# A change to a kernel

A Trainium2 kernel in Tile. Each change is traced through the code before it is run; then its result is given, and at the end why.

## The reference

~~~python
import math
import jax, jax.numpy as jnp
from jax import lax
import numpy as np
D_MODEL = 1024
BATCH = 1
SEQ = 512
DEPTH = 1
D_CONV = 1024
CONV_K = 31
D_RNN = 1280
LRU_HEADS = 16
LRU_BLOCK = D_RNN // LRU_HEADS
LRU_CONV_K = 4
LRU_C = 8.0
D_FF = ((int(math.ceil(8 * D_MODEL / 3)) + 255) // 256) * 256
IN_SPLITS = (2 * D_CONV, D_RNN, D_RNN, D_MODEL, D_MODEL)
D_IN = sum(IN_SPLITS)
EPS = 1e-6
kernel_name = "hybrid_conformer_conv_rglru_gated_block"
def rmsnorm(x, g):
    xf = x.astype(jnp.float32)
    y = xf * lax.rsqrt(jnp.mean(xf * xf, axis=-1, keepdims=True) + EPS)
    return (y * g.astype(jnp.float32)).astype(x.dtype)
def layernorm(x, g, b):
    xf = x.astype(jnp.float32)
    mu = jnp.mean(xf, axis=-1, keepdims=True)
    xc = xf - mu
    var = jnp.mean(xc * xc, axis=-1, keepdims=True)
    y = xc * lax.rsqrt(var + EPS) * g.astype(jnp.float32) + b.astype(jnp.float32)
    return y.astype(x.dtype)
def causal_depthwise_conv(u, w, b):
    k, c = w.shape
    u_pad = jnp.pad(u, ((0, 0), (k - 1, 0), (0, 0)))
    y = lax.conv_general_dilated(
        u_pad, w[:, None, :].astype(u.dtype), window_strides=(1,), padding='VALID',
        dimension_numbers=('NWC', 'WIO', 'NWC'), feature_group_count=c)
    return y + b.astype(u.dtype)
def _linear_recurrence_combine(left, right):
    a1, b1 = left
    a2, b2 = right
    return a1 * a2, a2 * b1 + b2
def rg_lru(xb, wa, ba, wx, bx, lam):
    bsz, s, d = xb.shape
    xf = xb.astype(jnp.float32)
    xh = xf.reshape(bsz, s, LRU_HEADS, LRU_BLOCK)
    r = jax.nn.sigmoid(jnp.einsum('bshi,hij->bshj', xh, wa.astype(jnp.float32)).reshape(bsz, s, d)
                       + ba.astype(jnp.float32))
    i = jax.nn.sigmoid(jnp.einsum('bshi,hij->bshj', xh, wx.astype(jnp.float32)).reshape(bsz, s, d)
                       + bx.astype(jnp.float32))
    log_a = -LRU_C * r * jax.nn.softplus(-lam.astype(jnp.float32))
    a = jnp.exp(log_a)
    mult = jnp.sqrt(-jnp.expm1(2.0 * log_a))
    bterm = mult * (i * xf)
    _, h = lax.associative_scan(_linear_recurrence_combine, (a, bterm), axis=1)
    return h.astype(xb.dtype)
def setup_inputs(seed: int = 0) -> dict:
    key = jax.random.key(seed)
    ks = jax.random.split(key, 32)
    f32 = jnp.float32
    L = DEPTH
    def nrm(k, shape, fan_in, scale=1.0):
        return jax.random.normal(k, shape, f32) * (scale * fan_in ** -0.5)
    def small(k, shape, s=0.02):
        return jax.random.normal(k, shape, f32) * s
    x = jax.random.normal(ks[0], (BATCH, SEQ, D_MODEL), f32)
    a0 = jax.random.uniform(ks[16], (L, D_RNN), f32, 0.9, 0.999)
    lru_lambda = jnp.log(a0) - jnp.log1p(-a0)
    return {
        "x": x,
        "norm1_g": 1.0 + small(ks[1], (L, D_MODEL)),
        "w_in": nrm(ks[2], (L, D_MODEL, D_IN), D_MODEL),
        "b_in": small(ks[3], (L, D_IN)),
        "conv_dw_w": nrm(ks[4], (L, CONV_K, D_CONV), CONV_K),
        "conv_dw_b": small(ks[5], (L, D_CONV)),
        "conv_ln_g": 1.0 + small(ks[6], (L, D_CONV)),
        "conv_ln_b": small(ks[7], (L, D_CONV)),
        "conv_w_out": nrm(ks[8], (L, D_CONV, D_MODEL), D_CONV),
        "conv_b_out": small(ks[9], (L, D_MODEL)),
        "lru_conv_w": nrm(ks[10], (L, LRU_CONV_K, D_RNN), LRU_CONV_K),
        "lru_conv_b": small(ks[11], (L, D_RNN)),
        "lru_wa": nrm(ks[12], (L, LRU_HEADS, LRU_BLOCK, LRU_BLOCK), LRU_BLOCK),
        "lru_ba": small(ks[13], (L, D_RNN)),
        "lru_wx": nrm(ks[14], (L, LRU_HEADS, LRU_BLOCK, LRU_BLOCK), LRU_BLOCK),
        "lru_bx": small(ks[15], (L, D_RNN)),
        "lru_lambda": lru_lambda,
        "lru_w_out": nrm(ks[17], (L, D_RNN, D_MODEL), D_RNN),
        "w_mix_out": nrm(ks[18], (L, D_MODEL, D_MODEL), D_MODEL),
        "norm2_g": 1.0 + small(ks[19], (L, D_MODEL)),
        "ffn_w1": nrm(ks[20], (L, D_MODEL, D_FF), D_MODEL),
        "ffn_w3": nrm(ks[21], (L, D_MODEL, D_FF), D_MODEL),
        "ffn_w2": nrm(ks[22], (L, D_FF, D_MODEL), D_FF),
        "norm_f_g": 1.0 + small(ks[23], (D_MODEL,)),
    }
def reference(x, norm1_g, w_in, b_in, conv_dw_w, conv_dw_b, conv_ln_g, conv_ln_b,
              conv_w_out, conv_b_out, lru_conv_w, lru_conv_b, lru_wa, lru_ba, lru_wx,
              lru_bx, lru_lambda, lru_w_out, w_mix_out, norm2_g, ffn_w1, ffn_w3, ffn_w2,
              norm_f_g):
    split_idx = list(np.cumsum(IN_SPLITS)[:-1])
    for l in range(DEPTH):
        h = rmsnorm(x, norm1_g[l])
        z = h @ w_in[l] + b_in[l]
        z_glu, z_rx, z_rg, z_ga, z_gb = jnp.split(z, split_idx, axis=-1)
        u = z_glu[..., :D_CONV] * jax.nn.sigmoid(z_glu[..., D_CONV:])
        u = causal_depthwise_conv(u, conv_dw_w[l], conv_dw_b[l])
        u = jax.nn.silu(layernorm(u, conv_ln_g[l], conv_ln_b[l]))
        y_a = u @ conv_w_out[l] + conv_b_out[l]
        xb = causal_depthwise_conv(z_rx, lru_conv_w[l], lru_conv_b[l])
        hb = rg_lru(xb, lru_wa[l], lru_ba[l], lru_wx[l], lru_bx[l], lru_lambda[l])
        y_b = (hb * jax.nn.gelu(z_rg, approximate=True)) @ lru_w_out[l]
        m = jax.nn.sigmoid(z_ga) * y_a + jax.nn.sigmoid(z_gb) * y_b
        x = x + m @ w_mix_out[l]
        h = rmsnorm(x, norm2_g[l])
        x = x + (jax.nn.silu(h @ ffn_w1[l]) * (h @ ffn_w3[l])) @ ffn_w2[l]
    return rmsnorm(x, norm_f_g)
_drawn_inputs = setup_inputs
def setup_inputs(seed=0):
    import zlib
    import numpy as np
    out = dict(_drawn_inputs(seed))
    spreads = {}
    factors = {'norm1_g': 5.179,
     'b_in': 2.971,
     'conv_dw_b': 16.362,
     'conv_ln_g': 40.078,
     'conv_ln_b': 42.212,
     'conv_b_out': 30.379,
     'lru_conv_b': 11.073,
     'lru_ba': 41.321,
     'lru_bx': 35.742,
     'norm2_g': 16.303,
     'norm_f_g': 24.489}
    for name, (base, spread) in spreads.items():
        noise = np.random.default_rng([zlib.crc32(name.encode()), seed]).standard_normal(out[name].shape)
        drawn = base * np.exp(spread * noise) if base else spread * noise
        out[name] = __import__('jax').numpy.asarray(drawn.astype(out[name].dtype))
    for name, factor in factors.items():
        out[name] = (out[name] * factor).astype(out[name].dtype)
    return out
~~~

## The kernel

This version passes the check below. Parts that the changes do not touch are left out, as marked.

~~~python
from contextlib import ExitStack, nullcontext
import concourse.bass as bass
import concourse.tile as tile
from concourse import mybir
from concourse.masks import make_identity
from concourse._compat import with_exitstack
F32 = mybir.dt.float32
F32R = mybir.dt.float32r
AF = mybir.ActivationFunctionType
ALU = mybir.AluOpType
P = 128
T = 512
D = 1024
DC = 1024
DR = 1280
DF = 2816
KC = 31
KL = 4
EPS = 1e-6
LRU_C = 8.0
NH, HB = 16, 80
NT = T // P
ND = D // P
NR = DR // P
NF = DF // P
SLOTS, SHORT = 61, 5
RAW = 4
HL = 5
AHEAD = 4
WARM, WARM_LATER = 13, 5
PACK = HB // 2
ROWS_G = HB + PACK
MEAN_LAG, LAG = 9, 7
LANE_IN, LANE_OUT, XB_LAG, STEP_ROOM, LOAD_AHEAD, GATE_LAG = 3, 0, 1, 8.3, 2, 2
WIDE = 3
SEVEN = (1, 2, 3, 4, 5, 6, 7, 8, 9, 10)
BEGUN, BEGUN_LATER = (1, 2), (3,)
SUMS_AT, SUMS_EVERY, OUT_SUMS_EVERY = 3, 1, 2
MIX_LATE_LAG, LATE_LAG = 2, 8
KEPT = {2: 1, 3: 2, 4: 3, 5: 4, 6: 5, 7: 6, 8: 7, 9: 7, 10: 7}
ROWS = [
    ("norm1_g", 8), ("b_in", 52), ("conv_dw_b", 8), ("conv_ln_g", 8), ("conv_ln_b", 8),
    ("conv_b_out", 8), ("lru_conv_b", 10),
    ("lru_lambda", 10), ("norm2_g", 8), ("lru_conv_w", 40),
    ("conv_dw_w", 248),
]
def head_rows(h):
    c0, c1, out = HB * h, HB * h + HB, []
    while c0 < c1:
        n = min(c1, P * (c0 // P + 1)) - c0
        out.append((c0 // P, c0 % P, c0 - HB * h, n))
        c0 += n
    return out
@with_exitstack
def tile_block(ctx, tc, a, out):
    nc = tc.nc
    pool = lambda name, bufs, **k: ctx.enter_context(tc.tile_pool(name=name, bufs=bufs, **k))
# ... lines 58 to 63 left out
    def tiles(tag, bufs):
        p_ = pool(tag, bufs)
        return lambda name, dtype=F32: p_.tile([P, T], dtype, tag=tag, name=name)
    longt, shortt = tiles("long", SLOTS), tiles("short", SHORT)
    def pairt(name, dtype=F32R):
        return longt(f"{name}h", dtype), longt(f"{name}l", dtype)
    def bank(name):
        return psum.tile([P, T], F32, tag="mm", name=name)
    def bank2(name):
        return psum2.tile([P, T], F32, tag="cv", name=name)
    vec, act, pe, pool_e = nc.vector, nc.scalar, nc.tensor, nc.gpsimd
    add = lambda o, x, y: vec.tensor_tensor(out=o, in0=x, in1=y, op=ALU.add)
    newest = {}
    put_off = []
    def sub(eng, o, x, y):
        return eng.tensor_tensor(out=o, in0=x, in1=y, op=ALU.subtract)
    def split_to(h, l, full, eng, copy=act.copy):
        copy(h, full)
        if eng is None:
            put_off.append((l, full, h.bitcast(F32)))
            return h, l
        last = sub(eng, l, full, h.bitcast(F32))
        newest["sub" if eng is pool_e else "low"] = last.ins
        return h, l
    def first_parts(h, l, full):
        for cs in (slice(0, T), slice(T, 2 * T)):
            (pool_e.tensor_copy if cs.start else act.copy)(h[:, cs], full[:, cs])
            newest["sub"] = sub(pool_e, l[:, cs], full[:, cs], h[:, cs].bitcast(F32)).ins
        return h, l
    def copy_halves(h, full):
        act.copy(h[:, :T], full[:, :T])
        act.copy(h[:, T:], full[:, T:])
    def lows_put_off(behind):
        while put_off:
            with tc.issue_after(behind):
                sub(vec, *put_off.pop(0))
    def split(name, full, eng, p_=None, copy=act.copy):
        p_ = p_ or pairt(name)
        return split_to(*p_, full, eng, copy)
# ... lines 103 to 105 left out
    loaded_raw = {}
    def wchunk(key, src, kt, cols, where="hl", lo=pool_e, after=None):
        chunks.append((key, src, kt, cols, where, lo, after))
    def load_chunk(i):
        key, src, kt, cols = chunks[i][:4]
        raw = raws.tile([P, 1024], F32, tag="raw", name=f"raw_{key}")
        if i == 0:
            for k in range(0, kt, 4):
                nc.sync.dma_start(raw[:, k * cols : (k + 4) * cols].rearrange("p (k n) -> p k n", k=4), src[:, k : k + 4, :])
        elif callable(src):
            src(raw)
        else:
            newest["load"] = newest["any"] = nc.sync.dma_start(raw[:, : kt * cols].rearrange("p (k n) -> p k n", k=kt), src).ins
        loaded_raw[i] = raw
    def emit_chunk():
        key, src, kt, cols, where, lo, after = chunks[emitted[0]]
# ... lines 122 to 127 left out
        if where == "gate":
            hl = hls.tile([P, 2, 1024], F32R, tag="hl", name=f"hl_{key}")
# ... lines 130 to 132 left out
        elif where == "hl":
            hl = hls.tile([P, 2, 1024], F32R, tag="hl", name=f"hl_{key}")
            if emitted[0] == 1:
                h, l = first_parts(hl[:, 0, :n], hl[:, 1, :n], rv)
            else:
                h, l = split_to(hl[:, 0, :n], hl[:, 1, :n], rv, lo, act.copy if emitted[0] > 2 else copy_halves)
            held[key] = (h.rearrange("p (k n) -> p k n", k=kt), l.rearrange("p (k n) -> p k n", k=kt))
        else:
            held[key] = [
                split_to(longt(f"{key}h{i}", F32R), longt(f"{key}l{i}", F32R), rv[:, i * T : (i + 1) * T], lo)
                for i in range(2)
            ]
    def emit_to(n):
        while emitted[0] < min(len(chunks), n):
            emit_chunk()
    def weights(key, ahead=AHEAD):
        i = next(i for i, c in enumerate(chunks) if c[0] == key)
        emit_to(i + 1 + ahead)
        newest["at"] = i
        return held.pop(key)
    w_in = a["w_in"][0].rearrange("(k p) n -> p k n", p=P)
    def w_in_chunk(m):
        wchunk(f"in{m}", w_in[:, :, m * P : (m + 1) * P], ND, P, lo=vec if len(chunks) == 1 else pool_e)
    GLU, RX, RG, GA, GB = 0, 16, 26, 36, 44
    gate_view = lambda v: v.rearrange("p (g e m n) -> p g e m n", g=2, e=2, m=2)
    def gate_chunk(q):
        def load(raw):
            v = gate_view(raw[:, :640])
            for g, name in enumerate(("lru_wa", "lru_wx")):
                w = a[name][0, 2 * q : 2 * q + 2]
                nc.sync.dma_start(v[PACK:ROWS_G, g, :, 0, :], w.rearrange("h r c -> r h c"))
                nc.sync.dma_start(v[:PACK, g].rearrange("p e m n -> p (e m) n"), w.rearrange("h (m r) c -> r (h m) c", m=2))
        def below(rv, h):
            x, y_ = (gate_view(v)[:ROWS_G] for v in (rv, h))
            act.copy(y_[:, :, :, 0, :], x[:, :, :, 0, :])
            sub(pool_e, y_[:, :, :, 1, :], x[:, :, :, 0, :], y_[:, :, :, 0, :].bitcast(F32))
            newest["sub"] = pool_e.tensor_copy(y_[:PACK, :, :, 1, :], x[:PACK, :, :, 1, :]).ins
        wchunk(f"gate{q}", load, 1, 640, where="gate", after=below)
    ORDER = """u0 u1 rx0 rx1 gb0 rx2 u2 gb1 h0 rx3 h1 h2 u3 rx4 h3 u4 h4 gb2 h5 rx5 h6 rg0 rx6 h7 u5 rx7 h8 gb3 rg1 rg2 rx8 h9 h10 rg3 gb4 u6 h11 rx9 h12 u7 h13 gb5 rg4 rg5 rg6 ga0 gb6 h14 ga1 gb7 ga2 rg7 h15 ga3 rg8 ga4 ga5 rg9 ga6 ga7""".split()
    ORDER = [(t.rstrip("0123456789"), int(t.lstrip("abcdefghijklmnopqrstuvwxyz"))) for t in ORDER]
    for kind, j in ORDER:
        if kind == "h":
            if j % 2 == 0:
                gate_chunk(j // 2)
        elif kind == "u":
            w_in_chunk(GLU + j)
            w_in_chunk(GLU + 8 + j)
        elif kind not in ("r", "g"):
            w_in_chunk({"rx": RX, "rg": RG, "gb": GB, "ga": GA}[kind] + j)
    lru_out = a["lru_w_out"][0].rearrange("(k p) n -> p k n", p=P)
    for j in range(8):
        for hf in range(2):
            wchunk(f"lo{j}_{hf}", lru_out[:, 5 * hf : 5 * hf + 5, j * P : (j + 1) * P], 5, P, lo=vec)
    conv_out = a["conv_w_out"][0].rearrange("(k p) n -> p k n", p=P)
    for j in [0, 4, 1, 5, 2, 6, 3, 7]:
        wchunk(f"co{j}", conv_out[:, :, j * P : (j + 1) * P], ND, P, lo=vec)
    dram = ctx.enter_context(tc.tile_pool(name="dram", bufs=1, space=bass.MemoryType.DRAM))
    IN_PLACE = ("t2", "t1", "t4", "t3")
    class Quartered:
        def __init__(self, name, w, kh, lo, parts=(), on_pool=(), put_off=()):
            self.name, self.w, self.kh = name, w, kh
            self.tile = lambda k, i: k + kh * i
            self.parts = {n: [None] * kh for n in parts}
            self.all_sums = {n: dram.tile([P, kh, T], F32, tag=f"{name}{n}", name=f"{name}{n}") for n in IN_PLACE if n not in parts}
            self.sums = {(n, k): v[:, k, :] for n, v in self.all_sums.items() for k in range(kh)}
            self.at = {}
            def quarter(n, k):
                if n[0] == "t":
                    return self.sums[n, k]
                i, h = int(n[1]) - 1, int(n[2]) - 1
                return w[:, self.tile(k, i), h * T : (h + 1) * T]
            def chunk(key, of):
                def load(raw_t):
                    for i, q in enumerate(of):
                        nc.sync.dma_start(raw_t[:, i * T : (i + 1) * T], quarter(*q))
                for i, q in enumerate(of):
                    self.at[q] = (f"{name}{key}", i)
                wchunk(f"{name}{key}", load, len(of), T, lo=None if key in put_off else pool_e if key in on_pool else lo)
            for p_ in (("b11", "t1", "b21"), ("t2", "t3", "b22"), ("t4",)):
                p_ = [n for n in p_ if n not in parts]
                for k in range(kh):
# ... lines 214 to 217 left out
        def order(self):
            return [self.tile(k, i) for k in range(self.kh) for i in range(2)]
        def get(self, k, *names, ahead=AHEAD):
            out = []
            for n in names:
                if n in self.parts:
                    out.append(self.parts[n][k])
                    continue
                key, i = self.at[n, k]
                if key not in self.loaded:
                    self.loaded[key] = weights(key, ahead)
                h, l = self.loaded[key]
                out.append((h[:, i, :], l[:, i, :]))
            return out
        loaded = {}
        def make_sums(self, k):
            q = [raws.tile([P, 1024], F32, tag="raw", name=f"{self.name}ws{k}_{i}") for i in range(2)]
            for i, v in enumerate(q):
                nc.sync.dma_start(v, self.w[:, self.tile(k, i), :])
            (q11, q12), (q21, q22) = ((v[:, :T], v[:, T:]) for v in q)
            add(q22, q22, q12)
            add(q12, q12, q11)
            add(q11, q22, q11)
            add(q21, q21, q11)
            for n, v in (("t1", q12), ("t2", q11), ("t3", q22), ("t4", q21)):
                if n in self.parts:
                    self.parts[n][k] = split(f"{self.name}{n}{k}", v, vec)
                else:
                    nc.sync.dma_start(self.sums[n, k], v)
    mixq = Quartered("mx", a["w_mix_out"][0].rearrange("(k p) n -> p k n", p=P), ND // 2, vec, ("t1", "t4"), put_off=("b22_2",))
    w1 = a["ffn_w1"][0].rearrange("(k p) n -> p k n", p=P)
    w3 = a["ffn_w3"][0].rearrange("(k p) n -> p k n", p=P)
    KF = NF // 2
    f_sums = {(n, i): dram.tile([P, 4, KF * P], F32, tag=f"fs{n}{i}", name=f"fs{n}{i}") for n in IN_PLACE for i in range(2)}
    f_cols = slice(min(SEVEN) * P, KF * P)
    def dram_sums(quarter, sums):
        b11, b12, b21, b22 = (quarter(i, h) for i in range(2) for h in range(2))
        t1, t2, t3, t4 = (sums[n] for n in ("t1", "t2", "t3", "t4"))
        copy = lambda o, x: pool_e.dma_start(o, x)
        plus = lambda o, x: pool_e.dma_start(o, x, accum_op=ALU.add)
        return [[(copy, t3, b12), (plus, t3, b22), (copy, t2, t3), (plus, t2, b11), (copy, t4, t2), (plus, t4, b21)], [(copy, t1, b11), (plus, t1, b12)]]
    def f_jobs():
        lists = []
        for c in range(4):
            for i, w_ in enumerate((w1, w3)):
                quarter = lambda q, h: w_[:, 4 * q + c, h * KF * P + f_cols.start : h * KF * P + f_cols.stop]
                lists += dram_sums(quarter, {n: f_sums[n, i][:, c, f_cols] for n in IN_PLACE})
        return lists
    def out_jobs():
        lists = []
        for k0 in range(0, KF, 3):
            k1 = min(k0 + 3, KF)
            quarter = lambda q, h: outq.w[:, q * KF + k0 : q * KF + k1, h * T : (h + 1) * T]
            lists += dram_sums(quarter, {n: v[:, k0:k1, :] for n, v in outq.all_sums.items()})
        return lists
    def in_turn(lists, width):
        lists = list(lists)
        active = []
        while lists or active:
            while lists and len(active) < width:
                active.append(lists.pop(0))
            for l in list(active):
                yield l.pop(0)
                if not l:
                    active.remove(l)
    def f_quarter(n, k, w_, c0, c1):
        c, j = 4 * (int(n[1]) - 1), k + KF * (int(n[2]) - 1)
        return w_[:, c + c0 : c + c1, j * P : (j + 1) * P]
    def f_both(n, k, lo=vec):
        def load(raw_t):
            for i, w_ in enumerate((w1, w3)):
                if n[0] == "b":
                    src = f_quarter(n, k, w_, 0, 4)
                else:
                    src = f_sums[n, i][:, :, k * P : (k + 1) * P]
                newest["any"] = nc.sync.dma_start(raw_t[:, i * T : (i + 1) * T].rearrange("p (k n) -> p k n", k=4), src).ins
        wchunk(f"f{n}_{k}", load, 8, P, lo=lo)
    def make_sums():
        f, o = in_turn(f_jobs(), 4), in_turn(out_jobs(), 4)
        n = 0
        for jobs, every in ((f, SUMS_EVERY), (o, OUT_SUMS_EVERY)):
            for eng, dst, src in jobs:
                while n < SUMS_AT or n % every:
                    n += 1
                    yield
                with tc.issue_after(newest["sub"]):
                    eng(dst, src)
                n += 1
                yield
    for k in BEGUN:
        for n in ("b11", "b21"):
            f_both(n, k, pool_e if (n, k) == ("b11", 2) else None if k == BEGUN[0] else vec)
    for k in BEGUN:
        f_both("t4", k, vec if k == BEGUN[0] else pool_e)
    for k in range(KF):
        if k in BEGUN + BEGUN_LATER:
            for n in ("b22", "t2", "t1", "t3"):
                f_both(n, k)
        elif k in SEVEN:
            for n in ("b11", "b21", "b22", "t2", "t1", "t3", "t4"):
                f_both(n, k)
        else:
            for j in (k, k + KF):
                wchunk(f"f1_{j}", w1[:, :, j * P : (j + 1) * P], ND, P, lo=vec if j else pool_e)
                wchunk(f"f3_{j}", w3[:, :, j * P : (j + 1) * P], ND, P, lo=vec)
            if k + 1 in SEVEN:
                for j in BEGUN_LATER:
                    for n in ("b11", "b21", "t4"):
                        f_both(n, j)
    outq = Quartered("o", a["ffn_w2"][0].rearrange("(k p) n -> p k n", p=P), NF // 2, vec, on_pool=("t4_6",))
    x2_kept = [[dram.tile([P, T], F32, tag=f"x2k{t}{h}", name=f"x2k{t}{h}") for h in range(2)] for t in range(NT)]
    n_rows = sum(n for _, n in ROWS)
    n_first = ROWS[0][1]
    par = consts.tile([P, n_rows], F32, name="par")
    row_at = lambda c: (0, c) if c < n_first else (1 + (c - n_first) // P, (c - n_first) % P)
    at, col, parts = 0, {}, []
    for name, n in ROWS:
        col[name] = at
        src = a[name]
        src = src.rearrange("l k (c p) -> (l k c) p", p=P) if len(src.shape) == 3 else src.rearrange("l (c p) -> (l c) p", p=P)
        done = 0
        while done < n:
            m = min(n - done, P - row_at(at + done)[1])
            parts.append((at + done, m, src[done : done + m, :]))
            done += m
        at += n
    rowt = [longt(f"rows{b}") for b in range(row_at(n_rows - 1)[0] + 1)]
    h_row = 2 * NH
    assert 0 < (n_rows - n_first) % P <= h_row
    pool_e.memset(rowt[-1][: 2 * h_row, :P], 0.0)
    def load_head_rows():
        for g, name in enumerate(("lru_ba", "lru_bx")):
            nc.sync.dma_start(rowt[-1][h_row + g * NH : h_row + (g + 1) * NH, :HB], a[name][0].rearrange("(h p) -> h p", p=HB))
    def load_rows(i, queue=nc.sync):
        lo, m, src = parts[i]
        b, r = row_at(lo)
        queue.dma_start(rowt[b][r : r + m, :P], src)
    x_nat = a["x"].rearrange("b (t p) d -> p (b t) d", p=P)
    wide = [wsums.tile([P, 1024], F32, tag="wsum", name=f"x{t}") for t in range(WIDE)]
    xt = [[w[:, :T], w[:, T:]] for w in wide] + [[longt(f"x{t}{h}") for h in range(2)] for t in range(WIDE, NT)]
    def load_x(t):
        if t < WIDE:
            nc.sync.dma_start(wide[t], x_nat[:, t, :])
            return
        for h in range(2):
            nc.sync.dma_start(xt[t][h], x_nat[:, t, h * T : (h + 1) * T])
    eps_t = consts.tile([P, 1], F32, name="eps_t")
    vec.memset(eps_t, EPS)
    warm = consts.tile([P, 1], F32, name="warm")
    act.activation(warm, eps_t, AF.Sqrt)
    first = [i for i, (lo, _, _) in enumerate(parts) if lo < n_first]
    for i in first:
        load_rows(i, nc.scalar)
    bh = consts.tile([HB, 2 * NH], F32, name="bh")
    ident = consts.tile([P, P], F32, name="ident")
    make_identity(nc, ident)
    ones = consts.tile([P, P], F32, name="ones")
    vec.memset(ones, 1.0)
    onesr = consts.tile([P, P], F32R, name="onesr")
    act.copy(onesr, ones)
    wp = bank2("warm")
    def warm_products(n):
        for _ in range(n):
            pe.matmul(wp[:, :P], ones, ones, start=True, stop=True)
# ... lines 382 to 384 left out
    def rows_turned(c0, c1, pt=None):
        if pt is None:
            pt = bank2(f"par_ps{c0}")
        for c in range(c0, c1, P):
            m = 2 * h_row if c0 and c1 - c <= h_row else min(P, c1 - c)
            pe.transpose(pt[:, c - c0 : c - c0 + m], rowt[row_at(c)[0]][:m, :P], ident[:m, :m])
        at = c - c0 + h_row
        (vec.tensor_copy if c0 else act.copy)(par[:, c0:c1], pt[:, : c1 - c0])
        if c0:
            act.activation(bh, pt[:HB, at : at + h_row], AF.Copy, scale=0.5)
    def pc(name, i):
        return par[:, col[name] + i : col[name] + i + 1]
    def mm3(ps, ws, xs, lo_last=False):
        n = 3 * len(ws)
        i = 0
        three = [((wh, xh), (wh, xl), (wl, xh)) for (wh, wl), (xh, xl) in zip(ws, xs)]
        if lo_last:
            three = [q[:2] for q in three] + [q[2:] for q in three]
        for l, r in (q for qs in three for q in qs):
            pe.matmul(ps, l, r, start=i == 0, stop=i == n - 1)
            i += 1
    def w_tiles(key, kt, ahead=AHEAD):
        h, l = weights(key, ahead)
        return [(h[:, k, :], l[:, k, :]) for k in range(kt)]
    stats = consts.tile([P, 3 * NT, 3], F32, name="stats")
    n_stats = [0]
    def rstd_mean(ss):
        vec.tensor_scalar(out=ss[:, 0:1], in0=ss[:, 0:1], scalar1=1.0 / D, scalar2=EPS, op0=ALU.mult, op1=ALU.add)
    def rstd_begin(half, junk, mean=True):
        i = n_stats[0]
        n_stats[0] += 1
        ss, r = stats[:, i, :2], stats[:, i, 2:3]
        act.activation(junk, half, AF.Square, accum_out=ss[:, 0:1])
        if mean:
            rstd_mean(ss)
        return ss, r
    def rstd_end(begun, half, junk, invert=True):
        ss, r = begun
        act.activation(junk, half, AF.Square, accum_out=ss[:, 1:2])
        newest["root"] = act.activation(r, ss[:, 1:2], AF.Sqrt, scale=1.0 / D, bias=ss[:, 0:1]).ins
        if invert:
            vec.reciprocal(r, r)
        return r
    def rstd_of(halves, junk, between=None):
        begun = rstd_begin(halves[0], junk[0])
        if between:
            between()
        return rstd_end(begun, halves[1], junk[1])
    def turn_half(name, rows, gname, dest, hf, bk, some):
        cs = slice(hf * 256, hf * 256 + 256)
        for c in some:
            ps = bk[c % len(bk)](f"{name}{hf}{c}")
            for t in range(2):
                src = rows[2 * hf + t][c // 4][:, (c % 4) * P : (c % 4 + 1) * P]
                pe.transpose(ps[:, t * P : (t + 1) * P], src, ident)
            g = pc(gname, c)
            h, l = (v[:, cs] for v in dest[c])
            last_h = act.activation(h, ps[:, :256], AF.Copy, scale=g)
            last = vec.scalar_tensor_tensor(out=l, in0=ps[:, :256], scalar=g, in1=h.bitcast(F32), op0=ALU.mult, op1=ALU.subtract)
        return last_h.ins, last.ins
    def spot(c, ps):
        return ((c % 4, c // 4 * 256), ((0, 1, 2, 3, 4, 5, 6, 4)[c], c == 7 and 256))[len(ps) == 7]
    def turn_rows(t, ps, at=0, n=None):
        for c in range(ND) if n is None else (0, 1, 2, 3, 4, 7, 5, 6)[at : at + n]:
            b, at = spot(c, ps)
            at += P * (t % 2)
            pe.transpose(ps[b][:, at : at + P], xt[t][c // 4][:, (c % 4) * P : (c % 4 + 1) * P], ident)
    def turned_parts(hf, ps, some=range(ND)):
        cs = slice(hf * 256, hf * 256 + 256)
        for c in some:
            g = pc("norm1_g", c)
            b, at = spot(c, ps)
            p_ = ps[b][:, at : at + 256]
            h, l = (v[:, cs] for v in h1p[c])
            act.activation(h, p_, AF.Copy, scale=g)
            vec.scalar_tensor_tensor(out=l, in0=p_, scalar=g, in1=h.bitcast(F32), op0=ALU.mult, op1=ALU.subtract)
    def parts_of(pair_tiles, cs=slice(0, T)):
        return [(h[:, cs], l[:, cs]) for h, l in pair_tiles]
    h1p = [pairt(f"h1{c}") for c in range(ND)]
    def half_sum(t):
        i = n_stats[0]
        n_stats[0] += 1
        ss, r = stats[:, i, :2], stats[:, i, 2:3]
        vec.tensor_tensor_reduce(out=shortt(f"n1j{t}1"), in0=xt[t][1], in1=xt[t][1], scale=1.0 / D, scalar=EPS, op0=ALU.mult, op1=ALU.add, accum_out=ss[:, 1:2])
        return ss, r
    def root(t, begun):
        ss, r = begun
        act.activation(shortt(f"n1j{t}0"), xt[t][0], AF.Square, accum_out=ss[:, 0:1])
        act.activation(r, ss[:, 0:1], AF.Sqrt, scale=1.0 / D, bias=ss[:, 1:2])
        return r
    def scale_part(t, cs, r):
        vec.tensor_scalar(out=xt[t][0][:, cs], in0=xt[t][0][:, cs], scalar1=r, scalar2=None, op0=ALU.mult)
    def first_sums(t):
        return root(t, half_sum(t))
    def scale_half(t, h, r, on_act=False):
        if on_act:
            act.activation(xt[t][h], xt[t][h], AF.Copy, scale=r)
        else:
            vec.tensor_scalar(out=xt[t][h], in0=xt[t][h], scalar1=r, scalar2=None, op0=ALU.mult)
    HALVES = [slice(0, 256), slice(256, 512)]
    EARLY = 2
    EARLY_IN = [(GLU + j + 8 * o) for j in range(EARLY) for o in range(2)]
    early = []
    def early_first(between):
        m = EARLY_IN[0]
        early.append((m, w_tiles(f"in{m}", ND, 0), bank(f"z{m}")))
        _, ws, ps = early[0]
# ... lines 492 to 494 left out
        for n, (m, c) in enumerate(order):
# ... lines 496 to 498 left out
            if n == 0:
                between()
    def early_mm(i, hf):
        m = EARLY_IN[i]
        if hf == 0:
            early.append((m, w_tiles(f"in{m}", ND, 0), bank(f"z{m}")))
        _, ws, ps = early[i]
        mm3(ps[:, HALVES[hf]], ws, parts_of(h1p, HALVES[hf]), lo_last=hf == 0)
    def early_whole(i):
        m = EARLY_IN[i]
        early.append((m, w_tiles(f"in{m}", ND, 0), bank(f"z{m}")))
        mm3(early[i][2], early[i][1], parts_of(h1p), lo_last=True)
    ET = mybir.EngineType
# ... lines 512 to 568 left out
    sm = consts.tile([P, 4, NR], F32, name="sm")
    c4, c8 = (consts.tile([P, NR], F32, name=n) for n in ("c4", "c8"))
# ... lines 571 to 574 left out
        lo, e, s, s2 = (sm[:, i, :] for i in range(4))
        vec.tensor_scalar(out=neg, in0=lam, scalar1=-1.0, scalar2=None, op0=ALU.mult)
        vec.tensor_tensor(out=ab, in0=lam, in1=neg, op=ALU.max)
        vec.tensor_scalar(out=lo, in0=neg, scalar1=0.0, scalar2=None, op0=ALU.max)
# ... lines 579 to 581 left out
        vec.tensor_tensor(out=s, in0=inv, in1=e, op=ALU.mult)
# ... lines 583 to 587 left out
        vec.scalar_tensor_tensor(out=po, in0=po, scalar=1.0, in1=s, op0=ALU.add, op1=ALU.mult)
        vec.scalar_tensor_tensor(out=po, in0=po, scalar=2.0, in1=lo, op0=ALU.mult, op1=ALU.add)
        vec.tensor_scalar(out=c8, in0=po, scalar1=-LRU_C / 2, scalar2=None, op0=ALU.mult)
        vec.tensor_scalar(out=c4, in0=po, scalar1=-LRU_C / 4, scalar2=None, op0=ALU.mult)
    def b_in(m):
        return pc("b_in", m)
    ready = {m: ps for m, _, ps in early}
    def in_mm(m):
        if m in ready:
            return ready.pop(m)
        ws = w_tiles(f"in{m}", ND, 0)
        ps = bank(f"z{m}")
        mm3(ps, ws, h1)
        return ps
# ... lines 602 to 604 left out
    def dw(c, s):
        return pc("conv_dw_w", (KC - 1 - s) * 8 + c)
# ... lines 607 to 627 left out
    def column_mean(name, tot, scale):
        ps = bank2(f"{name}p")
        for i, v in enumerate(tot):
            pe.matmul(ps, onesr, v, start=i == 0, stop=i == 1)
        act.activation(ps, ps, AF.Copy, scale=scale)
        return ps
# ... lines 634 to 636 left out
        for _ in range(MEAN_LAG):
# ... lines 638 to 651 left out
        for _ in range(LAG):
# ... lines 653 to 656 left out
        for _ in range(6):
# ... lines 658 to 666 left out
    def beside_one():
        for _ in range(4 * len(lanes)):
            lane = lanes.pop(0)
            made = next(lane, None)
            if made is not None:
                lanes.append(lane)
            if made:
                return True
            if not lanes:
                break
        return not lanes and next(norm, False)
    def run_beside(n):
        for _ in range(n):
            if not beside_one():
                break
            room[0] -= 1
    def later(steps, after=0):
        held_back.append([at_step[0] + after, steps])
    def run_due():
# ... lines 686 to 688 left out
        while active:
            for entry in list(active):
                wait = next(entry[1], None)
                if wait is None or wait:
                    active.remove(entry)
                if wait:
# ... lines 695 to 697 left out
    def stt(cost=1, **k):
        room[0] -= cost
        return vec.scalar_tensor_tensor(**k)
    def tt(cost=1, **k):
        room[0] -= cost
        return vec.tensor_tensor(**k)
    def step(base, j):
        ps = in_mm(base + j)
        at_step[0] += 1
        room[0] = min(room[0], 0) + STEP_ROOM
        return ps
    def end_step():
        load_ahead()
        run_due()
        cast_ahead()
        run_beside(int(max(room[0], 0)))
    def move(f, *args):
        f(*args)
        yield 0
    def glu(j, pv, pg):
        act.activation(pv, pv, AF.Identity, scale=0.5, bias=b_in(GLU + j))
        sg = shortt(f"sg{j}")
        act.activation(sg, pg, AF.Tanh, scale=0.5, bias=b_in(GLU + 8 + j))
        yield 0
        uj = longt(f"u{j}")
        stt(out=uj, in0=sg, scalar=1.0, in1=pv, op0=ALU.add, op1=ALU.mult)
        u.append(uj)
# ... lines 725 to 764 left out
    def heads(h, banks):
        for g, ps in enumerate(banks):
            t = longt(f"tg{h}_{g}")
            act.activation(t[:HB], ps[:HB], AF.Tanh, scale=0.5, bias=bh[:, g * NH + h : g * NH + h + 1])
            later(move(turn_back, h, g, t), 1)
            yield 0
    def turn_back(h, g, t):
        for tl, r, o, n in head_rows(h):
            if (tl, g) not in turned_back:
                turned_back[tl, g] = longt(f"th{tl}_{g}")
            nc.sync.dma_start(turned_back[tl, g][r : r + n, :], t[o : o + n, :])
            rows_back[tl] = rows_back.get(tl, 0) + n
            if rows_back[tl] == 2 * P:
                later(gates(tl), GATE_LAG)
    head_chunk = [None]
    def head_mms(h):
        if h % 2 == 0:
            head_chunk[0] = gate_view(weights(f"gate{h // 2}", 0))
        assert h in gathered
        banks = []
        for g in range(2):
            ps = bank(f"g{h}_{g}")
            for m in range(2):
                pe.matmul(ps[:HB], head_chunk[0][:ROWS_G, g, h % 2, m, :], ext[h][m][:ROWS_G], start=m == 0, stop=m == 1)
            banks.append(ps)
        return banks
    def gates(j):
        th, i_ = (turned_back.pop((j, g)) for g in range(2))
        r_ = bank(f"gr{j}")
        A = longt(f"ea{j}")
# ... lines 795 to 807 left out
    def cast_ahead():
        to = min(newest["at"] + AHEAD, emitted[0] + 2)
        emit_to(to)
    def load_ahead():
        at = newest["at"] + AHEAD
        for i in range(at, at + LOAD_AHEAD):
            if i < len(chunks) and i not in loaded_raw and i >= emitted[0]:
                load_chunk(i)
    rec, scanned = {}, []
    def recur(j):
        A, m2 = rec.pop(j)
        mu = bank(f"mu{j}")
        act.activation(mu, m2, AF.Sqrt, scale=-0.0625)
        yield 0
        yield 0
        yield 0
        tt(out=mu, in0=xb[j], in1=mu, op=ALU.mult)
        yield 0
        room[0] -= 2
        vec.tensor_tensor_scan(xb[j], A, mu, 0.0, op0=ALU.mult, op1=ALU.add)
        scanned.append(j)
    sgb, sga = [None] * 8, [None] * 8
    def sig(base, j, ps, dest, name):
        dest[j] = longt(f"{name}{j}")
        act.activation(dest[j], ps, AF.Sigmoid, bias=b_in(base + j))
        yield 0
    def half_sig(j, ps):
        sgb[j] = longt(f"sgb{j}")
        act.activation(sgb[j], ps, AF.Tanh, scale=0.5, bias=b_in(GB + j))
        yield 0
    y = [None] * NR
    def rg(j, ps):
        while j not in scanned:
            yield 1
        act.activation(ps, ps, AF.Gelu_apprx_tanh, bias=b_in(RG + j))
# ... lines 843 to 852 left out
        y[j] = p_
    f_sums_steps = make_sums()
    with tc.manual_schedule(engines={ET.PE, ET.Activation, ET.DVE, ET.SP}):
        for kind, j in ORDER:
            next(f_sums_steps, None)
            if kind == "u" and j < EARLY:
                for _ in glu(j, in_mm(GLU + j), in_mm(GLU + 8 + j)):
                    pass
                run_beside(2)
                emit_to(emitted[0] + 2)
# ... lines 863 to 873 left out
            elif kind == "ga":
                later(sig(GA, j, step(GA, j), sga, "sga"), 1)
            elif kind == "h":
                later(heads(j, head_mms(j)))
                continue
            end_step()
        while held_back:
            at_step[0] += 1
            run_due()
    for j in range(8):
        ws = w_tiles(f"lo{j}_0", 5) + w_tiles(f"lo{j}_1", 5)
        ps = bank(f"yb{j}")
        mm3(ps, ws, y)
        vec.scalar_tensor_tensor(out=sgb[j], in0=sgb[j], scalar=1.0, in1=ps, op0=ALU.add, op1=ALU.mult)
        run_beside(7)
        next(f_sums_steps, None)
        if j in (2, 4, 6):
            mixq.make_sums(j // 2 - 1)
    yb = sgb
    run_beside(1000)
    LO, HI = HALVES
    class Sevenfold:
        def __init__(self, q, lag=0, behind=False):
            self.lag, self.kept, self.behind = lag, 0, behind
            self.q, self.uv, self.ops, self.waiting = q, [], [], []
            self.name, self.kh = q.name, q.kh
        def tile(self, j, make):
            k, i = j % self.kh, j // self.kh
            if i == 0:
                self.uv.append((longt(f"{self.name}u{k}"), longt(f"{self.name}v{k}")))
            for dst, cs in zip(self.uv[k], HALVES):
                make(cs, dst[:, HALVES[i]])
            if i:
                self.waiting.append((k, *self.uv[k]))
                self.release(self.kept)
        def release(self, keep=0):
            while len(self.waiting) > keep:
                self.pair(*self.waiting.pop(0))
        def pair(self, k, ua, va):
            n = self.name
            u_ = split(f"{n}us{k}", ua, vec)
            s1 = shortt(f"{n}s1{k}")[:, LO]
            sub(vec, s1, va[:, LO], va[:, HI])
            sp = longt(f"{n}s1p{k}", F32R)
            split_to(sp[:, LO], sp[:, HI], s1, vec)
            e = longt(f"{n}e{k}")
            sub(vec, e[:, HI], ua[:, LO], va[:, LO])
            sub(vec, va[:, LO], s1, ua[:, LO])
            add(e[:, LO], ua[:, HI], va[:, LO])
            self.ops.append((u_, sp, e, va))
        def product(self, banks, i, x_, w_, start, stop, again=False, cs=slice(0, T)):
            (xh, xl), (wh, wl) = x_, w_
            ts = slice(i * P, (i + 1) * P)
            for n, (l_, r_) in enumerate(((xh, wh), (xh, wl), (xl, wh))):
                pe.matmul(banks[i][:, cs], l_[:, ts], r_[:, cs], start=start and n == 0, stop=stop and n == 2, skip_group_check=again)
        def run(self, sums, begun, end):
# ... lines 930 to 934 left out
            def split_late():
                k = len(late)
                if k < kh:
                    late.append((split(f"{n}eb{k}", self.ops[k][2], vec), split(f"{n}vb{k}", self.ops[k][3], vec)))
# ... lines 939 to 955 left out
            def second(k, wb22, wt2, wt3):
                e, va = late[k]
                todo = [(r7, quarter(e, HI), wt3), (r1, quarter(va, LO), wt2), (r2, quarter(e, LO), wb22)]
                ends = k == kh - 1
                order = [(r, i) for i in range(2) for r in (1, 2)] + [(0, 0), (0, 1)] if ends else [(r, i) for r in range(3) for i in range(2)]
                for r, i in order:
                    self.product(todo[r][0], i, *todo[r][1:], r != 1 and k == 0, ends, r == 1)
            def third(i, ks, closing=kh - 1, cs=slice(0, T), banks=None, opening=None):
                for k in ks:
                    self.product(banks or r1, i, quarter(late[k][1], HI), *get(k, "t4"), k == opening, k == closing, not banks, cs)
            for k in range(kh - 1):
                second(k, *get(k, "b22", "t2", "t3"))
                split_late()
                if k == 0 or k == kh - 2:
                    lows_put_off(newest["low"] if k else last_sum)
                if k == 0:
# ... lines 972 to 974 left out
            act.activation(warm, late[-1][1][0][:, :1].bitcast(F32), AF.Sqrt, scale=0.0, bias=eps_t)
            last = get(kh - 1, "b22", "t2", "t3", ahead=AHEAD - 1)
            end(lambda: second(kh - 1, *last), plus, less, r1, r2, r7, third)
    m7 = Sevenfold(mixq, MIX_LATE_LAG, True)
    for n, j in enumerate(mixq.order()):
        ws = w_tiles(f"co{j}", ND)
        ps = bank(f"ya{j}")
        mm3(ps, ws, un)
        o = sga[j]
        vec.scalar_tensor_tensor(out=o, in0=ps, scalar=pc("conv_b_out", j), in1=o, op0=ALU.add, op1=ALU.mult)
        m7.tile(j, lambda cs, dst: add(dst, o[:, cs], yb[j][:, cs]))
        if n == 0:
            mixq.make_sums(3)
        if n == 5:
            x2 = [[longt(f"x2{t}{h}") for h in range(2)] for t in range(NT)]
            for t in range(NT):
                for h in range(2):
                    nc.sync.dma_start(x2[t][h], x_nat[:, t, h * T : (h + 1) * T])
        next(f_sums_steps, None)
    for _ in f_sums_steps:
        pass
    h2p = [pairt(f"h2{c}") for c in range(ND)]
    xs = []
    f_full = []
    def full(dst, c, cs):
        newest["full"] = pool_e.tensor_tensor(out=dst, in0=h2p[c][0][:, cs].bitcast(F32), in1=h2p[c][1][:, cs].bitcast(F32), op=ALU.add).ins
    def mix_end(second, plus, less, r1, r2, r7, third):
        sc = [[longt(f"xs{t}{h}") for h in range(2)] for t in range(NT)]
        xs.extend(sc)
        begun = [rstd_begin(x2[t][0], sc[t][0], False) for t in range(2)]
        def scale(t, i, r):
            newest["scaled"] = vec.tensor_scalar(out=sc[t][i], in0=x2[t][i], scalar1=r, scalar2=None, op0=ALU.mult).ins
        def scaled(t, h, some=(0, 1)):
            r = rstd_end(begun[t], x2[t][h], sc[t][h])
            for i in range(2):
                if i in some:
                    scale(t, i, r)
                nc.sync.dma_start(x2_kept[t][i][:, :], x2[t][i])
            return r
        with tc.manual_schedule(engines={ET.PE, ET.Activation, ET.DVE}):
# ... lines 1015 to 1028 left out
            for q in range(2):
                turn_half("th", xs, "norm2_g", h2p, 0, [bank, bank2], range(4 * q, 4 * q + 4))
                for i in range(2):
                    third(i, [2 + q])
            for c in range(ND):
                f_full.append(longt(f"hf{c}"))
                full(f_full[c][:, LO], c, LO)
            for i in range(2):
# ... lines 1037 to 1046 left out
    def ffn_out(j, p1, p3):
        s_ = shortt(f"si{j}")
        act.activation(s_, p1, AF.Silu)
        def make(cs, dst):
            newest["now"] = vec.tensor_tensor(out=dst, in0=s_[:, cs], in1=p3[:, cs], op=ALU.mult).ins
        o7.tile(j, make)
# ... lines 1053 to 1070 left out
    def f_product(k, got, ps, x_, w_, again=False, ahead=AHEAD, between=None):
        got[w_] = weights(f"f{w_}_{k}", ahead)
        for i in range(2):
            h, l = (v[:, 4 * i : 4 * i + 4, :] for v in got[w_])
            for c, (xh, xl) in enumerate(f_in[x_]):
                for m, (lw, rx_) in enumerate(((h, xh), (h, xl), (l, xh))):
                    pe.matmul(
                        ps[:, HALVES[i]], lw[:, c, :], rx_, start=not (again or i or c or m),
                        stop=bool(i and c == 3 and m == 2), skip_group_check=True,
                    )
            if i == 0 and between:
                between()
    left = []
    def left_over(behind):
        while left:
            with tc.issue_after(behind):
                out_of(*left.pop(0))
    def out_of(c, dst):
        act.activation(c[:, LO], c[:, LO], AF.Silu)
        newest["now"] = vec.tensor_tensor(out=dst, in0=c[:, LO], in1=c[:, HI], op=ALU.mult).ins
    class Seven:
        def __init__(self, k):
            self.k, self.got, self.c21 = k, {}, None
            self.uv = longt(f"ou{k}"), longt(f"ov{k}")
        def half(self, bank_2=bank2, between=None, **kw):
            k = self.k
            self.r1, self.r2 = bank(f"fr1_{k}"), bank_2(f"fr2_{k}")
            f_product(k, self.got, self.r1, "a11", "b11", **kw)
            if not between:
                self.copy()
            f_product(k, self.got, self.r2, "a12", "b21", between=between, **kw)
        def copy(self):
            self.c11 = shortt(f"c11_{self.k}")
            left_over(act.copy(self.c11, self.r1).ins)
        def first(self, wait=False):
            add(self.c11, self.r2, self.c11)
            if wait:
                left.append((self.c11, self.uv[0][:, LO]))
            else:
                out_of(self.c11, self.uv[0][:, LO])
        def fourth(self, c):
            if c == 0:
                self.t4, self.r4 = weights(f"ft4_{self.k}", 0), bank(f"fr4_{self.k}")
            xh, xl = f_in["a22"][c]
            for i in range(2):
                h, l = (v[:, 4 * i + c, :] for v in self.t4)
                for m, (lw, rx_) in enumerate(((h, xh), (h, xl), (l, xh))):
                    pe.matmul(self.r4[:, HALVES[i]], lw, rx_, start=not (i or c or m), stop=bool(i and c == 3 and m == 2), skip_group_check=True)
        def fourth_end(self):
            self.c21 = longt(f"c21_{self.k}")
            act.copy(self.c21, self.r4)
        def rest(self):
            k, got, r1, (u_, v_) = self.k, self.got, self.r1, self.uv
            r3, r5, r7 = bank(f"fr3_{k}"), bank2(f"fr5_{k}"), bank(f"fr7_{k}")
            f_product(k, got, r3, "s4", "b22")
            f_product(k, got, r1, "s2", "t2", True)
            q = shortt(f"q_{k}")
            left_over(act.copy(q, r1).ins)
            f_product(k, got, r5, "s1", "t1")
            sub(vec, q, r5, q)
            c12 = shortt(f"c12_{k}")
            add(c12, r3, q)
            out_of(c12, u_[:, HI])
            o7.release(KEPT.get(k, 0))
            f_product(k, got, r7, "s3", "t3")
            c21 = self.c21
            if c21 is None:
                c21 = shortt(f"c21_{k}")
                act.copy(c21, r7)
            else:
                add(c21, r1, c21)
                add(c21, r7, c21)
            sub(vec, q, q, r7)
            out_of(q, v_[:, HI])
            if self.c21 is None:
                f_product(k, got, r1, "a22", "t4", True)
                add(c21, r1, c21)
            if k + 1 in SEVEN and k + 1 not in BEGUN + BEGUN_LATER:
                left.append((c21, v_[:, LO]))
            else:
# ... lines 1151 to 1185 left out
    for k in range(KF):
# ... lines 1187 to 1194 left out
        o7.release(KEPT.get(k, 0))
        o7.kept = KEPT.get(k, 0)
        for j in (k, k + KF):
            p1, p3 = bank(f"f1_{j}"), bank(f"f3_{j}")
            mm3(p1, w_tiles(f"f1_{j}", ND), h2)
            mm3(p3, w_tiles(f"f3_{j}", ND), h2)
            ffn_out(j, p1, p3)
        if k + 1 in SEVEN:
            for j in BEGUN_LATER:
                b = begun[j] = Seven(j)
                b.half()
                b.first()
                for c in range(4):
                    b.fourth(c)
                b.fourth_end()
    x2 = [[longt(f"x2b{t}{h}") for h in range(2)] for t in range(NT)]
    gf = pairt("gf", F32)
    o_nat = out.rearrange("b (t p) d -> p (b t) d", p=P)
    def loads(k):
        o7.release(max(len(o7.waiting) - 1, 0))
        if 2 <= k < 10:
            t, h = divmod(k - 2, 2)
            nc.sync.dma_start(x2[t][h], x2_kept[t][h][:, :])
        elif k == 10:
            for h in range(2):
                nc.sync.dma_start(gf[h], a["norm_f_g"][h * T : (h + 1) * T].partition_broadcast(P))
    def finish(t):
        o = [shortt(f"of{t}{i}") for i in range(2)]
        def scaled(i):
            vec.tensor_tensor(out=o[i], in0=x2[t][i], in1=gf[i], op=ALU.mult)
        def between():
            for i in range(2):
                scaled(i)
        r = rstd_of(x2[t], [bank2(f"jk{t}{i}") for i in range(2)], between)
        vec.tensor_scalar(out=o[1], in0=o[1], scalar1=r, scalar2=None, op0=ALU.mult)
        act.activation(o[0], o[0], AF.Copy, scale=r)
        for i in (1, 0):
            nc.sync.dma_start(o_nat[:, t, i * T : (i + 1) * T], o[i])
    def finish_both(plus, r1, third, ks):
        split = ks[-2]
        to = lambda cs, b_: add(x2[3][0][:, cs], b_[:, cs], x2[3][0][:, cs])
        with tc.manual_schedule(engines={ET.PE, ET.Activation, ET.DVE, ET.SP}):
# ... lines 1237 to 1258 left out
            act.activation(jk[1][1][:, LO], x_[:, LO], AF.Square, accum_out=ss[:, 1:2])
            pool_e.tensor_tensor(out=o[3][0][:, LO], in0=x_[:, LO], in1=gf[0][:, LO], op=ALU.mult)
            to(HI, r1[1])
            vec.tensor_tensor_reduce(out=o[3][0][:, HI], in0=x_[:, HI], in1=x_[:, HI], scale=1.0 / D, scalar=ss[:, 0:1], op0=ALU.mult, op1=ALU.add, accum_out=r3)
# ... lines 1263 to 1289 left out
_INS = [
# ... lines 1291 to 1295 left out
_OUTS = [((1, T, D), "float32")]
def kernel(**inputs):
# ... lines 1298 to 1304 left out
    for name in _INS:
        arr = _np.ascontiguousarray(inputs[name])
        arrays[f"in_{name}_dram"] = arr
        args[name] = nc.dram_tensor(f"in_{name}_dram", arr.shape, _mybir.dt.from_np(arr.dtype), kind="ExternalInput").ap()
    outs = [
        nc.dram_tensor(f"out_{i}_dram", shape, _mybir.dt.from_np(_np.dtype(dtype)), kind="ExternalOutput").ap()
# ... lines 1311 to 1317 left out
~~~

## The check

Each version is built for the chip and then run in the instruction-level simulator with its race detector on. The run must end, and the outputs must be finite and agree with the reference within bounds. A version can fail by a data race, a semaphore race, a deadlock, NaN or inf, wrong values, a read of memory that it has not written, or a refusal by the build. The simulator fills memory that was never written with NaN and refuses most reads of bytes that still belong to an earlier tile. Tile gives a tile its slot at its first write; tiles of one tag take their slots in the order in which the code first writes them, while other ready work may be reordered; a deadlock over slots is found when the kernel is built. The race detector takes semaphore waits and drains, with what follows from them, as order. Queue order serves between TensorE's matmuls and transposes, except in the row-tile case below; on another engine it does not order a compute instruction's write after an earlier compute instruction's read, whatever the distance. It also counts as data races, when nothing orders them, two engines on one PSUM bank and 32-partition quadrant, reads included; two matmuls from different row tiles of one tiling mode into one bank and quadrant; and two Pool instructions in which different Q7 cores both read or both write the same 16 partitions, the cores being counted from each operand's start partition. A wait on an engine's compute instruction covers its earlier compute instructions. Most reads of SBUF or PSUM bytes last written under another tensor's name are refused, padding included.

## Change 1, to the kernel above

~~~diff
--- before.py
+++ after.py
@@ -35,7 +35,7 @@
 WIDE = 3
 SEVEN = (1, 2, 3, 4, 5, 6, 7, 8, 9, 10)
 BEGUN, BEGUN_LATER = (1, 2), (3,)
-SUMS_AT, SUMS_EVERY, OUT_SUMS_EVERY = 3, 1, 2
+SUMS_AT = 3
 MIX_LATE_LAG, LATE_LAG = 2, 8
 KEPT = {2: 1, 3: 2, 4: 3, 5: 4, 6: 5, 7: 6, 8: 7, 9: 7, 10: 7}
 ROWS = [
@@ -182,10 +182,10 @@
     lru_out = a["lru_w_out"][0].rearrange("(k p) n -> p k n", p=P)
     for j in range(8):
         for hf in range(2):
-            wchunk(f"lo{j}_{hf}", lru_out[:, 5 * hf : 5 * hf + 5, j * P : (j + 1) * P], 5, P, lo=vec)
+            wchunk(f"lo{j}_{hf}", lru_out[:, 5 * hf : 5 * hf + 5, j * P : (j + 1) * P], 5, P)
     conv_out = a["conv_w_out"][0].rearrange("(k p) n -> p k n", p=P)
     for j in [0, 4, 1, 5, 2, 6, 3, 7]:
-        wchunk(f"co{j}", conv_out[:, :, j * P : (j + 1) * P], ND, P, lo=vec)
+        wchunk(f"co{j}", conv_out[:, :, j * P : (j + 1) * P], ND, P)
     dram = ctx.enter_context(tc.tile_pool(name="dram", bufs=1, space=bass.MemoryType.DRAM))
     IN_PLACE = ("t2", "t1", "t4", "t3")
     class Quartered:
@@ -293,16 +293,12 @@
                 newest["any"] = nc.sync.dma_start(raw_t[:, i * T : (i + 1) * T].rearrange("p (k n) -> p k n", k=4), src).ins
         wchunk(f"f{n}_{k}", load, 8, P, lo=lo)
     def make_sums():
-        f, o = in_turn(f_jobs(), 4), in_turn(out_jobs(), 4)
-        n = 0
-        for jobs, every in ((f, SUMS_EVERY), (o, OUT_SUMS_EVERY)):
-            for eng, dst, src in jobs:
-                while n < SUMS_AT or n % every:
-                    n += 1
-                    yield
+        for _ in range(SUMS_AT):
+            yield
+        for jobs in (f_jobs(), out_jobs()):
+            for start, dst, src in in_turn(jobs, 4):
                 with tc.issue_after(newest["sub"]):
-                    eng(dst, src)
-                n += 1
+                    start(dst, src)
                 yield
     for k in BEGUN:
         for n in ("b11", "b21"):
@@ -315,7 +311,7 @@
                 f_both(n, k)
         elif k in SEVEN:
             for n in ("b11", "b21", "b22", "t2", "t1", "t3", "t4"):
-                f_both(n, k)
+                f_both(n, k, pool_e if n in ("b22", "t3") else vec)
         else:
             for j in (k, k + KF):
                 wchunk(f"f1_{j}", w1[:, :, j * P : (j + 1) * P], ND, P, lo=vec if j else pool_e)
@@ -886,7 +882,8 @@
         mm3(ps, ws, y)
         vec.scalar_tensor_tensor(out=sgb[j], in0=sgb[j], scalar=1.0, in1=ps, op0=ALU.add, op1=ALU.mult)
         run_beside(7)
-        next(f_sums_steps, None)
+        for _ in range(1 + j % 2):
+            next(f_sums_steps, None)
         if j in (2, 4, 6):
             mixq.make_sums(j // 2 - 1)
     yb = sgb
@@ -991,8 +988,6 @@
                 for h in range(2):
                     nc.sync.dma_start(x2[t][h], x_nat[:, t, h * T : (h + 1) * T])
         next(f_sums_steps, None)
-    for _ in f_sums_steps:
-        pass
     h2p = [pairt(f"h2{c}") for c in range(ND)]
     xs = []
     f_full = []
@@ -1123,6 +1118,7 @@
             k, got, r1, (u_, v_) = self.k, self.got, self.r1, self.uv
             r3, r5, r7 = bank(f"fr3_{k}"), bank2(f"fr5_{k}"), bank(f"fr7_{k}")
             f_product(k, got, r3, "s4", "b22")
+            next(f_sums_steps, None)
             f_product(k, got, r1, "s2", "t2", True)
             q = shortt(f"q_{k}")
             left_over(act.copy(q, r1).ins)
@@ -1132,6 +1128,7 @@
             add(c12, r3, q)
             out_of(c12, u_[:, HI])
             o7.release(KEPT.get(k, 0))
+            next(f_sums_steps, None)
             f_product(k, got, r7, "s3", "t3")
             c21 = self.c21
             if c21 is None:
@@ -1207,6 +1204,7 @@
                 for c in range(4):
                     b.fourth(c)
                 b.fourth_end()
+    assert next(f_sums_steps, "done") == "done"
     x2 = [[longt(f"x2b{t}{h}") for h in range(2)] for t in range(NT)]
     gf = pairt("gf", F32)
     o_nat = out.rearrange("b (t p) d -> p (b t) d", p=P)
~~~

### Trace

1. Diff in order.
 - Constants: `SUMS_EVERY` and `OUT_SUMS_EVERY` go; `SUMS_AT = 3` stays.
 - `lo{j}_{hf}` and `co{j}` chunks: the low part moves from `vec` to the default `pool_e` (tags "raw", "hl").
 - `make_sums()`: three empty yields, then one DRAM-to-DRAM job per yield, f jobs first, then out jobs.
 - `f_both` for k not begun: `b22` and `t3` lows go to Pool.
 - lo loop: one or two job steps per trip. After the co loop the draining loop is removed.
 - `rest`: two `next(f_sums_steps, None)`. After the k loop: an assert that the generator has finished.

2. Removed names. The printed users of `SUMS_EVERY` and `OUT_SUMS_EVERY` are only the constants line and the old loop in `make_sums`, and both are rewritten. The tuple `(f_jobs(), out_jobs())` is now evaluated on the fourth `next`. `outq` is assigned before the ORDER loop makes the first call, so it is bound by then.

3. Job count. `dram_sums` returns lists of 6 and 2, so 8 jobs. `f_jobs` runs c in 0..3 and i in 0..1: 8 × 8 = 64. `out_jobs` runs k0 = 0, 3, 6, 9 (KF = 11): 4 × 8 = 32. The total is 96. Calls 1 to 3 yield empty; job m runs on call m + 3; job 96 runs on call 99; call 100 ends the generator.

4. Call count. ORDER holds 8 u, 10 rx, 8 gb, 16 h, 10 rg and 8 ga: 60 tokens. The `next` sits at the head of the loop, before the `continue` of "h", so all 60 count. The lo loop gives 1+2+1+2+1+2+1+2 = 12, making 72. The co loop gives 8, making 80. `rest` gives 2 for each k in SEVEN (ten values), making 100. Does the assert fire? With 100 calls the generator is exhausted and the next call returns "done". Part of the k loop that calls `rest` is left out. The printed `rest` is the place where `c12` and the third and fourth quarters of each seven-product block are formed, so each k in 1..10 needs it once. The assert holds on that count, with no call to spare beyond the one that ends the generator.

5. Are the f sums written before they are read? Job 64 runs on call 67. Calls 61 to 67 fall as j0: 61; j1: 62, 63; j2: 64; j3: 65, 66; j4: 67. It is thus traced in lo trip 4. The first reader of `f_sums` is chunk `ft4_1`, behind the remaining lo chunks, eight co chunks, all mixq chunks and the four `b11`/`b21` chunks of k = 1, 2. With AHEAD = 4, trip 4 cannot reach it; even LOAD_AHEAD = 2 more would not. The read follows the write in program order, so Tile records the dependency through the DRAM tile.

6. Are the out sums written before they are read, now that the drain is gone? Jobs 65 to 76 run on calls 68 to 79 and job 77 on call 80. Jobs 78 to 96 fall in `rest`: k = 1 takes 81 and 82, k = 5 takes 89 and 90, k = 10 takes 99 and 100. So job 96 is traced in `rest` of k = 10, just after `f_product(..., "b22")`. The chunks of k = 10 are b11, b21, b22, t2, t1, t3, t4 (offsets 0 to 6), and offset 7 is the first outq chunk. `weights("fb22_10")` does `emit_to(i + 1 + 4)` with i = 2, so it emits offsets below 7, ending at `ft4_10`. Then comes job 96. The following `weights("ft2_10")` has i = 3 and emits offset 7, the first `o` chunk. The write is traced before any outq load by exactly one chunk.

7. Could a raw load run further ahead than emission? `load_ahead` does, but it is called from `end_step`, which belongs to the ORDER phase. The head of `emit_chunk` is left out and is not guessed at; `load_chunk` as printed takes one index. Even if the first `o` chunk were loaded one early, its groups would be the ones with low k, whose `b11 → t1` lists precede those of k0 = 9. The order therefore stands on the printed lines.

8. Accumulating DMAs. The Trainium skill's page on DMA bandwidth and descriptors says that an accumulate reads its destination and writes it later, with nothing holding the bytes between, so the earlier DMA's semaphore must be waited for. In one list, `(copy, t3, b12)`, `(plus, t3, b22)`, `(copy, t2, t3)` and so on name the same DRAM slices, and Tile draws those edges from the access history. `in_turn(jobs, 4)` interleaves lists on different c, i or k0 slices, or different sum names, so active lists are disjoint. The width and order within f and within out are as before.

9. `issue_after(newest["sub"])`. Every writer of `newest["sub"]` in the printed code is a Pool instruction: `split_to` with `pool_e`, `first_parts`, and the gate `tensor_copy`. The changed lo, co, b22 and t3 chunks update it with a Pool `sub`, the same engine as the job. At call 4, the first chunk (`first_parts`) has been emitted, since the early product for u0 needs it, so the key exists. Does `newest["low"]` lose its writers? `mixq.make_sums` splits t1 and t4 with `vec`, and `pair` splits with `vec`; both come before the printed use in `run` when k is nonzero. Some of `run` and `mix_end` is left out.

10. Legality of the moved subtractions. They read the fp32 raw and `h.bitcast(F32)` and write F32R in SBUF, as gb, rx and rg chunks do on Pool. No PSUM operand appears. All operands start at partition 0, so each Q7 core meets only its own 16 partitions in both neighbours.

11. Slots. A chunk's `hl` slot is taken by the ScalarE `copy`, the first write; the Pool `sub` comes second. HL = 5 equals the current chunk plus AHEAD. A raw slot (RAW = 4) is now freed by Pool. Can Pool be held for ever? A job on Pool waits only for earlier sum DMAs or its NoSync predecessor; it has no SBUF operand. Job 96 sits behind the newest Pool sub of an earlier chunk, `ft3_10` (offset 5), which reuses the slot of offset 0, whose matmuls are already traced. `mixq.make_sums` takes two raw slots, which need earlier Pool subs, and those need only their own copies. No edge leads back, so no cycle over slots forms.

12. DVE work moved out of the manual schedule. Late ORDER steps emit `lo` chunks; their subs leave the DVE order and go to Pool, which is outside `manual_schedule`. Consumers are matmuls that Tile makes wait on the writer, so only timing moves.

13. Weighing. Arithmetic and values are unchanged: the same jobs, the same operands, another engine for fp32 subtraction. The riskiest new access is the first load of an outq sum against job 96. It is closed by `next(f_sums_steps, None)` standing right after `f_product(k, got, r3, "s4", "b22")`, one chunk before emission reaches `o`. The assert is met with 100 calls against the 99 yields. The residue is the left-out part of the k loop and of `emit_chunk`. The forecast is a pass.

Verdict before the run: it passes the check (chance of passing: 88 in 100).

### Result

The version passed the check. It also gave the right result on a Trainium2 chip.

## Why change 1 passed

A near version produced NaN or inf:

~~~text
NonfiniteError: ot4_93 has 65536 nan elements, 100%
~~~

From that version to this one:

~~~diff
--- before.py
+++ after.py
@@ -883,5 +883,6 @@
         vec.scalar_tensor_tensor(out=sgb[j], in0=sgb[j], scalar=1.0, in1=ps, op0=ALU.add, op1=ALU.mult)
         run_beside(7)
-        next(f_sums_steps, None)
+        for _ in range(1 + j % 2):
+            next(f_sums_steps, None)
         if j in (2, 4, 6):
             mixq.make_sums(j // 2 - 1)
@@ -1204,5 +1205,5 @@
                     b.fourth(c)
                 b.fourth_end()
-    assert next(f_sums_steps, None) is None
+    assert next(f_sums_steps, "done") == "done"
     x2 = [[longt(f"x2b{t}{h}") for h in range(2)] for t in range(NT)]
     gf = pairt("gf", F32)
~~~

The easiest thing to break was the number of generator steps, because the hunk that removes `for _ in f_sums_steps:` takes away the drain that ran every leftover job.

`make_sums` now needs 3 empty calls plus one per job. There are 64 f jobs and 32 out jobs, so 99 calls are needed. The callers give 60 in ORDER, 12 in the lo loop through `for _ in range(1 + j % 2)`, 8 in the co loop and 20 in `rest`: 100 in all. Job 96 runs on call 99, after `f_product(k, got, r3, "s4", "b22")` of k = 10. That is before emission reaches the first `o` chunk.

The near version made one call per lo trip, 96 in all, so only jobs 1 to 93 ran by then. Working through `in_turn`, the last three jobs, all of k0 = 9, are `(plus, t1, b12)`, `(copy, t4, t2)` and `(plus, t4, b21)`. The `t4` sums of k = 9 and 10 were therefore never written. The message fits: `ot4_93` is 100% NaN with 65536 elements, one [128, 512] slice. Which k it was is likely one of these two.

Its assert, `next(f_sums_steps, None) is None`, could not fire, since every bare `yield` also gives None. The sentinel "done" makes the test real. The rule comes from the code and the simulator's NaN fill.

The trace in hindsight. The forecast was right. Steps 3, 4 and 6 decided it, and their recount holds: 96 jobs, 99 yields, 60 + 12 + 8 + 20 = 100 calls, job 96 on call 99. Step 4 assumed that the left-out part of the k loop calls `rest` once for each of the ten k. The pass settles this, because the assert needs at least 99 calls. Step 7 left the head of `emit_chunk` open; the pass shows that no sum was loaded too early in this build. Step 11's claim that no slot cycle forms is settled by the successful build. Steps 9 and 12 rested partly on left-out lines, and the clean run closes them for this version.

To carry over. When a draining loop is removed from a generator that writes memory, count its yields against every call site and place the last write before its first reader. Check too that the completion assert uses a sentinel that a bare `yield` cannot return.
